# A change to a kernel

A Trainium2 kernel in Tile. Each change is traced through the code before it is run; then its result is given, and at the end why.

## The inputs

From the reference program:

~~~python
D_MODEL = 1024
BATCH = 1
SEQ = 512
DEPTH = 1
DEC_BATCH = 8
DEC_SEQ = 8
PAST_LEN = 2048
PAGE_SIZE = 128
N_META = 16
DA_HEADS = 4
DA_HEAD_DIM = 64
DA_QK_WIDTH = DA_HEADS * 2 * DA_HEAD_DIM
DA_V_WIDTH = DA_HEADS * 2 * DA_HEAD_DIM
Q_BLOCK = 128
GDN_HEADS = 4
GDN_DK = 128
GDN_DV = 128
GDN_K_WIDTH = GDN_HEADS * GDN_DK
GDN_V_WIDTH = GDN_HEADS * GDN_DV
GDN_QKV_WIDTH = 2 * GDN_K_WIDTH + GDN_V_WIDTH
GDN_CONV = 4
GDN_CHUNK = 64
D_FF = 2816
FFN_CONV = 3
RMS_EPS = 1e-6
IN_WIDTHS = (DA_QK_WIDTH, DA_QK_WIDTH, DA_V_WIDTH, GDN_QKV_WIDTH, GDN_V_WIDTH, GDN_HEADS, GDN_HEADS, D_MODEL, D_MODEL)
D_IN = sum(IN_WIDTHS)
SPLIT_POINTS = tuple(int(s) for s in np.cumsum(IN_WIDTHS)[:-1])
kernel_name = 'hybrid_diffattn_gdn_convffn_step'
~~~

The reference program's inputs, by name, type and shape:

~~~text
x_prompt: float32 [1, 512, 1024]
x_sample: float32 [8, 8, 1024]
cache_k: float32 [1, 160, 128, 4, 2, 64]
cache_v: float32 [1, 160, 128, 4, 128]
page_table: int32 [8, 16]
state_gdn: float32 [1, 8, 4, 128, 128]
state_gdn_conv: float32 [1, 8, 3, 1536]
state_ffn_conv: float32 [1, 8, 2, 2816]
meta_tokens: float32 [16, 1024]
ln_mix_pre: float32 [1, 1024]
ln_mix_post: float32 [1, 1024]
ln_ffn_pre: float32 [1, 1024]
ln_ffn_post: float32 [1, 1024]
w_in: float32 [1, 1024, 5640]
da_lambda_q1: float32 [1, 64]
da_lambda_k1: float32 [1, 64]
da_lambda_q2: float32 [1, 64]
da_lambda_k2: float32 [1, 64]
da_subln: float32 [1, 128]
gdn_conv_w: float32 [1, 4, 1536]
gdn_a_log: float32 [1, 4]
gdn_dt_bias: float32 [1, 4]
gdn_norm: float32 [1, 128]
w_branch_a: float32 [1, 512, 1024]
w_branch_b: float32 [1, 512, 1024]
w_out: float32 [1, 1024, 1024]
w_ffn_in: float32 [1, 1024, 5632]
ffn_conv_w: float32 [1, 3, 2816]
ffn_conv_b: float32 [1, 2816]
w_down: float32 [1, 2816, 1024]
~~~

## The kernel

This version passes the check below. Parts that the changes do not touch are left out, as marked.

~~~python
import math
from contextlib import ExitStack
import numpy as np
import concourse.bass as bass
import concourse.tile as tile
from concourse import mybir
F32 = mybir.dt.float32
F32R = mybir.dt.float32r
I32 = mybir.dt.int32
AF = mybir.ActivationFunctionType
ALU = mybir.AluOpType
AX = mybir.AxisListType
PSUM = bass.MemoryType.PSUM
D = 1024
SEQ = 512
NM = 16
NB = 8
TS = 8
# ... lines 19 to 22 left out
DFF = 2816
NF = DFF // 128
D_IN = 5640
EPS = 1e-6
LAM_INIT = 0.8 - 0.6 * math.exp(-0.3 * 0)
NEG = -1e30
NS = NB * TS
NQ = SEQ + NS + 2
NT = SEQ + NS + NM
CS = SEQ
# ... lines 33 to 36 left out
CHUNKS = tuple((128 * c, 128) for c in range(4)) + ((CS, NS + NM),)
# ... lines 38 to 41 left out
LEVELS = {128: tuple(n for n in (8, 16, 32) if n >= BASE), NTL: tuple(n for n in (8,) if n >= BASE)}
_CONST = {}
def _lay_out_constants():
# ... lines 45 to 61 left out
    same = blk[:, None] == blk[None, :]
# ... lines 63 to 84 left out
    sm = np.zeros((128, 2 * NB - 1, TS))
# ... lines 86 to 88 left out
    c0, c1 = np.zeros((128, 1)), np.zeros((128, 1))
    m0, m1 = np.zeros((128, 1)), np.zeros((128, 1))
    for h in range(H):
        for m in range(2):
            for e in range(2):
                for q in range(TS):
                    r = 32 * h + 16 * e + TS * m + q
                    sm[r] = NEG
                    sm[r, NB - 1 + e, : q + 1] = 0.0
                    sel[r, e, TS * h + q] = 1.0
                    (c0, c1)[m][r] = 1.0
# ... lines 100 to 105 left out
    put("sample_mask", sm)
# ... lines 107 to 109 left out
    for name, a in (("c0", c0), ("c1", c1), ("m0", m0), ("m1", m1)):
# ... lines 111 to 113 left out
DELAY = (
    13.61, 3.59, 0.94, 0.6, 6.0, 1.52, 1.66, 1.43, 1.32, 1.05, 0.93, 0.17, 26.0, 0.69, 0.9, 0.77,
    0.09, 0.85, 0.38, 2.28, 0.14, 0.6, 0.74, 2.36, 6.91, 0.77, 1.4, 5.18, 1.38, 1.46, 12.26,
)
KEYS = 2
CUT_S = 832
CUT_O = 512
MAKE_W = 70.0
WRAW, WLO = 3, 4
# ... lines 123 to 128 stand in the diff
MAIN_1 = 600.0
MAIN_2 = 1e9
REST_W = 165.0
class Body:
    BANKS = {"d": 2, "t": 3, "g": 2, "s": 1, "m": 1}
    def __init__(self, tc, ctx, a, o):
        self.tc, self.nc, self.ctx, self.a, self.o = tc, tc.nc, ctx, a, o
        self.n = 0
# ... lines 137 to 140 left out
    def pool(self, stack, name, bufs=1, space=None, side=None):
        kw = {"reuse_waits": "tile"}
        if space is not None:
            kw["space"] = space
        if side is not None:
            kw["side"] = side
        return stack.enter_context(self.tc.tile_pool(name=name, bufs=bufs, **kw))
    def t(self, pool, shape, tag, dt=F32, bufs=None):
        kw = {} if bufs is None else {"bufs": bufs}
        return pool.tile(list(shape), dt, tag=tag, name=self.name(tag), **kw)
# ... lines 151 to 153 left out
    def psd(self):
        self.turn = (self.turn + 1) % len(self.banks)
        return self.ps(self.banks[self.turn])
    def ps4(self, tag):
        return self.ps(tag).rearrange("p (k c) -> p k c", k=4)
# ... lines 159 to 161 left out
    def run(self):
        nc, ctx = self.nc, self.ctx
        self.cpool = self.pool(ctx, "cpool")
        self.wpool = self.pool(ctx, "wpool")
# ... lines 166 to 169 left out
        self.mhalf = self.t(self.cpool, [128, 32], "mhalf")
        nc.vector.memset(self.mhalf, -0.5)
        self.x2d = self.t(self.dram, [NQ, D], "x2d")
        self.psum = self.pool(ctx, "psum", space=PSUM)
        self.banks, self.turn = "d", 0
        with ExitStack() as sm:
            with ExitStack() as s1:
# ... lines 177 to 179 left out
                with ExitStack() as s2:
                    self.keep = self.pool(s2, "keep")
                    self.x = self.parts(self.pool(s2, "xpool"), "x", 8, HALF_T)
                    with ExitStack() as s:
                        first = self.embed(self.pool(s, "embed", 2, side="right"))
                    self.gproj = self.pool(s2, "gproj")
                    da = ExitStack()
                    dpool = self.pool(da, "da")
                    self.psum_m = self.pool(da, "psum_m", space=PSUM)
                    self.da_queries(dpool, first)
                    with ExitStack() as s:
                        tmp = self.pool(s, "gs", side="right")
# ... lines 192 to 197 stand in the diff
                        da.close()
                        self.chain = True
                        self.psum_g = self.pool(ctx, "psum_g", space=PSUM)
                        with ExitStack() as s:
# ... lines 202 to 207 stand in the diff
                        self.gates, self.gtpool = {}, self.pool(sm, "gates", side="right")
                        for i in range(16):
                            yield from self.gate(i)
                        while not self.spare:
                            yield None
# ... lines 213 to 221 stand in the diff
                key: tuple(self.t(fx, [128, 4, NC], f"f{p}{key}", F32R) for p in ("hi", "lo")) for key in ("11", "12", "21", "22")
            }
            for key in ("12", "22"):
# ... lines 225 to 231 stand in the diff
                self.ffn_out(self.pool(s1, "gh"), self.pool(s1, "fo"), self.pool(s1, "w3"))
    def mm(self, out, lhsT, rhs, **kw):
        n = math.prod(rhs.shape[1:])
        self.work += (1.68e-3 if lhsT.dtype == F32 and lhsT.shape[1] > 32 else 0.42e-3) * n
        return self.nc.tensor.matmul(out, lhsT, rhs, **kw).ins
    def drain(self, gen):
        for step in gen:
            if step is None:
                self.idle += 0.1
    def merge(self, *streams):
        live = [[g, total, 0.0, 0.0] for g, total in streams]
# ... lines 243 to 261 left out
    def load_w(self, src):
        n = src.shape[0] // 128
        raw = self.t(self.wpool, [128, 512], "wraw", bufs=WRAW)[:, : 128 * n].rearrange("p (k c) -> p k c", k=n)
        self.nc.sync.dma_start(raw, src.rearrange("(k p) c -> p k c", p=128))
        return raw
    def split(self, hi, lo, raw, eng=None):
        self.nc.scalar.copy(hi, raw)
        (eng or self.nc.vector).tensor_tensor(out=lo, in0=raw, in1=hi.bitcast(F32), op=ALU.subtract)
    def raw_w(self, src, c0, k0=0, nk=8):
        return [
            self.load_w(src[128 * (k0 + k) : 128 * (k0 + min(k + 4, nk)), c0 : c0 + 128]) for k in range(0, nk, 4)
        ]
    def split_w(self, raws, pool=None, eng=None):
        his, los = [], []
        pool = pool or self.wpool
        hi = self.t(pool, [128, 8, 128], "whi", F32R, bufs=2 if pool is self.wpool else 3)
        for j, raw in enumerate(raws):
            n = raw.shape[1]
            lo = self.t(pool, [128, 4, 128], "wlo", F32R, bufs=WLO if pool is self.wpool else 6)
            self.split(hi[:, 4 * j : 4 * j + n], lo[:, :n], raw, eng)
            his += [hi[:, 4 * j + i] for i in range(n)]
            los += [lo[:, i] for i in range(n)]
        return his, los
    def weight(self, src, c0, k0=0, nk=8, pool=None):
        return self.split_w(self.raw_w(src, c0, k0, nk), pool)
    def parts(self, pool, tag, nk, halves):
        return [
            (c0, *(self.t(pool, [128, nk, c1 - c0], f"{tag}{p}{c0}", F32R) for p in ("hi", "lo"))) for c0, c1 in halves
        ]
    def part(self, x, c):
        c0, hi, lo = [e for e in x if e[0] <= c[0]][-1]
        return hi[:, :, c[0] - c0 : c[1] - c0], lo[:, :, c[0] - c0 : c[1] - c0]
    def project(self, ps, w, x, c):
        nc = self.nc
        hi, lo = w
# ... lines 297 to 311 left out
        hi, lo = w
# ... lines 313 to 321 left out
    def rsqrt(self, dst, src, scale, eps, rows, n):
        nc = self.nc
        nc.vector.tensor_scalar(dst, src, scale, eps, op0=ALU.mult, op1=ALU.add)
        nc.gpsimd.tensor_tensor(out=dst, in0=dst, in1=self.mhalf[:rows, :n], op=ALU.pow)
    def lifted(self, out, in0, in1, cut):
        self.nc.gpsimd.tensor_tensor(out=out[:, cut:], in0=in0[:, cut:], in1=in1[:, cut:], op=ALU.mult)
    def inverse_root(self, dst, src, scale, add, tmp):
        nc = self.nc
        v, w, half = tmp
        nc.vector.tensor_scalar(v, src, scale, add, op0=ALU.mult, op1=ALU.add)
        nc.scalar.activation(w, v, AF.Sqrt)
        nc.vector.tensor_scalar(half, src, -0.5 * scale, -0.5 * add, op0=ALU.mult, op1=ALU.add)
        nc.vector.reciprocal(dst, w)
# ... lines 335 to 352 left out
    def embed(self, pool):
        nc, a = self.nc, self.a
        with ExitStack() as stack:
            psum = self.pool(stack, "psum_e", space=PSUM)
            lnb = self.t(psum, [128, D], "lnb", bufs=1)
            row = self.t(pool, [1, D], "row", bufs=1)
# ... lines 359 to 363 left out
    def embedded(self, pool, lnb, row, ones):
        nc, a = self.nc, self.a
        xs, raws = [], []
        for i in range(5):
            rows = 128 if i < 4 else NTL
            x = self.t(pool, [128, D], "x", bufs=5)
# ... lines 370 to 376 left out
            if i in (1, 3):
                raws.append(self.raw_w(a["w_in"][0], C_Q + 128 * len(raws)))
        def square(i):
            x, rows = xs[i]
            junk = self.t(pool, [128, D], "junk", bufs=1)
            ss = self.t(self.small, [128, 1], "ss", bufs=4)
            nc.scalar.activation(junk[:rows], x[:rows], AF.Square, accum_out=ss[:rows])
            r[i] = self.t(self.small, [128, 1], "r", bufs=4)
            self.rsqrt(r[i][:rows], ss[:rows], 1.0 / D, EPS, rows, 1)
        def scale(i):
            x, rows = xs[i]
            y[i] = self.t(pool, [128, D], "xs", bufs=3)
# ... lines 389 to 396 left out
        def product(i, fine=FINE):
            out = []
            yield from self.dense_steps(w[i], self.x, HALF_Q[0], out, fine)
            first.append((w[i], out))
        with self.tc.manual_schedule(engines=engines):
            for c in (0, 512, D):
                self.mm(lnb[:, c : c + 512] if c < D else self.ps("s"), ones, row[:, c % D : c % D + 512], start=True, stop=True)
# ... lines 404 to 412 left out
            self.drain(product(0))
# ... lines 414 to 418 left out
            steps = product(1, 4)
# ... lines 420 to 425 left out
    def to_transposed(self, xs, rows, hi, lo):
        for g in range(2):
            p = self.ps4("t")
# ... lines 429 to 431 left out
            self.split(hi[:, 4 * g : 4 * g + 4], lo[:, 4 * g : 4 * g + 4], p[:, :, :rows])
    def gdn_scalars(self, pool):
# ... lines 434 to 436 left out
        raw = self.t(pool, [128, 8, 8], "baw")
        nc.sync.dma_start(raw, w[:, C_BA : C_BA + 8].rearrange("(k p) c -> p k c", p=128))
# ... lines 439 to 442 left out
        hi = self.t(pool, [128, 8, 8], "bahi", F32R)
        lo = self.t(pool, [128, 8, 8], "balo", F32R)
        nc.vector.tensor_copy(hi, raw)
        nc.vector.tensor_tensor(out=lo, in0=raw, in1=hi.bitcast(F32), op=ALU.subtract)
# ... lines 447 to 452 left out
        for i, (c0, n) in enumerate(CHUNKS):
            self.transpose(p[:n, i, :], bat[:, c0 : c0 + n])
# ... lines 455 to 469 left out
        nc.gpsimd.tensor_tensor(
            out=sqb, in0=beta, in1=half, op=ALU.pow
# ... lines 472 to 484 left out
        w1 = tmp("gw1")
        nc.vector.tensor_scalar(w1, u, 1.0, None, op0=ALU.add)
        ln = tmp("gln")
        nc.scalar.activation(ln, w1, AF.Ln)
        d = tmp("gd")
        nc.vector.tensor_scalar(d, w1, -1.0, None, op0=ALU.add)
# ... lines 491 to 493 left out
        nc.vector.reciprocal(d, d)
# ... lines 495 to 600 left out
    def gdn_project(self, h, st):
# ... lines 602 to 606 left out
        st.update(q=q, kt=kt, vt=vt)
# ... lines 608 to 610 left out
        for part in (1, 0, 2):
            wt = self.weight(w, C_G + 512 * part + 128 * h)
# ... lines 613 to 622 left out
    def gdn_gate(self, h, z2):
        nc = self.nc
        wt = self.weight(self.a["w_in"][0], C_Z + 128 * h)
# ... lines 626 to 633 left out
    def gdn_chain(self, h, st):
# ... lines 635 to 661 left out
        rp = self.ps4("g")
# ... lines 663 to 675 left out
        ss = self.t(pool, [128, 2, 5], "gss")
        nc.vector.memset(ss, 1.0)
# ... lines 678 to 680 left out
        pk, pq, pv, pt = self.ps4("t"), self.ps4("t"), None, None
# ... lines 682 to 684 left out
        for i in range(4):
            nc.scalar.activation(junk, pk[:, i], AF.Square, accum_out=ss[:, 0, i : i + 1])
        for i in range(4):
            self.transpose(pq[:, i], q[:, 128 * i : 128 * i + 128])
            nc.scalar.activation(junk, pq[:, i], AF.Square, accum_out=ss[:, 1, i : i + 1])
        yield DELAY[2]
        pt = self.ps4("t")
# ... lines 692 to 694 left out
        for j in range(2):
            nc.scalar.activation(junk[:NTL], pt[:NTL, j], AF.Square, accum_out=ss[:NTL, j, 4:5])
        nc.vector.tensor_scalar(vn[:NTL, 4], pt[:NTL, 2], self.hsb[:NTL, 4, h : h + 1], None, op0=ALU.mult)
        yield DELAY[3]
        pv = self.ps4("t")
# ... lines 700 to 703 left out
        for e in range(2):
            self.rsqrt(rr[:, e], ss[:, e], 0.25, EPS, 128, 5)
# ... lines 706 to 718 left out
        p = self.ps4("t")
# ... lines 720 to 729 left out
        on = self.t(pool, [128, 5, 128], "on")
# ... lines 731 to 739 left out
        y, at = res["yt"], res["att"]
# ... lines 741 to 782 left out
        def states():
            for b4, vm in vms:
                hp = self.ps4("g")
# ... lines 786 to 820 left out
        self.rsqrt(f, so, 1.0 / 128, EPS, 128, 5)
# ... lines 822 to 828 left out
        p = self.ps4("t")
# ... lines 830 to 839 left out
    def gdn_base(self, kk, q, dec, res):
# ... lines 841 to 849 left out
        lt, at = dec["big_low"], dec["big_up"]
        def gram(rhs, m):
            gp = self.ps4("g")
# ... lines 853 to 892 left out
    def gdn_solve(self, res):
# ... lines 894 to 904 left out
        def product(out, lhsT, rhs):
            for i in range(4):
                self.mm(out[:, i], lhsT[:, i], rhs[:, i], start=True, stop=True)
# ... lines 908 to 917 left out
        cp = self.ps4("t")
# ... lines 919 to 924 left out
        for j, s in enumerate(LEVELS[128]):
            zp = self.ps4("g")[:, :, :w]
            product(zp, lm, c)
# ... lines 928 to 933 left out
            dp = self.ps4("g")[:, :, :w]
            product(dp, x, z)
# ... lines 936 to 944 left out
            tp = self.ps4("t")
# ... lines 946 to 952 left out
        zp = self.ps4("g")
# ... lines 954 to 957 left out
        tp = self.ps4("t")
# ... lines 959 to 962 left out
        dp = self.ps4("g")
# ... lines 964 to 996 left out
    def da_queries(self, pool, first):
# ... lines 998 to 1008 left out
        for h in range(H):
            wt, out = first[h] if h < len(first) else (self.weight(w, C_Q + 128 * h), [])
# ... lines 1011 to 1014 left out
            for m in range(2):
                r = slice(64 * m, 64 * m + 64)
                new = pb[r, CS - b0 : CM - b0].rearrange("p (i e t) -> p i e t", e=2, t=TS)
                for e in range(2):
                    c0 = 16 * e + 8 * m
                    nc.vector.tensor_scalar(
                        self.qb[r, :, h].rearrange("p (i e) c -> p i e c", e=2)[:, :, e, c0 : c0 + 8], new[:, :, e],
# ... lines 1022 to 1050 left out
    def da_keys(self, pool, h, res):
        nc, a, o = self.nc, self.a, self.o
        w = a["w_in"][0]
        for part, c0 in ((0, C_K), (1, C_V)):
            wt = self.weight(w, c0 + 128 * h)
# ... lines 1056 to 1068 left out
            p1 = self.ps4("t")
# ... lines 1070 to 1154 left out
    def prompt_attention(self, pool, h, st):
        nc = self.nc
        on = self.t(pool, [128, 4, 128], "on", bufs=1)
# ... lines 1158 to 1160 left out
        tp = self.ps4("t")
# ... lines 1162 to 1164 left out
    def prompt_rows(self, pool, h, st, on, order):
# ... lines 1166 to 1168 left out
        for i in order:
# ... lines 1170 to 1186 left out
            for s, mx in zip(pr, mxs):
                nm = self.t(self.keep, [128, 1], "nm", bufs=4)
                nc.vector.tensor_scalar(nm, mx[:, 1:2], -1.0, None, op0=ALU.mult)
                sm = self.t(self.keep, [128, 1], "sm", bufs=4)
                nc.scalar.activation(s[:, :n], s[:, :n], AF.Exp, bias=nm, accum_out=sm)
                rc = self.t(self.keep, [128, 1], "rc", bufs=4)
                nc.vector.reciprocal(rc, sm)
# ... lines 1194 to 1203 left out
            tp = self.ps4("t")
# ... lines 1205 to 1218 left out
    def head_norm(self, pool, on):
        nc = self.nc
        rows, nh = on.shape[0], on.shape[1]
        ss = self.t(self.keep, [128, 4], "hss", bufs=2)[:rows, :nh]
        junk = self.t(pool, [128, 128], "hjunk", bufs=1)
        for h in range(nh):
            nc.scalar.activation(junk[:rows], on[:, h], AF.Square, accum_out=ss[:, h : h + 1])
        self.rsqrt(ss, ss, 1.0 / 128, EPS, rows, nh)
        for h in range(nh):
            nc.vector.scalar_tensor_tensor(
                out=on[:, h], in0=on[:, h], scalar=ss[:, h : h + 1], in1=self.sub[:rows], op0=ALU.mult, op1=ALU.mult
            )
    def sample_attention(self, pool):
# ... lines 1232 to 1239 left out
        def entry(cache, i):
            tag = cache is ck, i // 4
            if tag not in entries:
                with ExitStack() as s:
# ... lines 1244 to 1258 left out
        for pr in range(NB // 2):
# ... lines 1260 to 1263 left out
            for g in range(4):
                sp = self.ps("s")
                for u in range(2):
                    kts = []
                    for e in range(2):
                        kp = pages(ck, [(2 * pr + e) * NPG + 4 * g + 2 * u + j for j in range(2)])
                        kt = self.t(pool, [128, H, 256], "KT", bufs=4)
                        for j in range(2):
                            tp = self.ps4("t")
# ... lines 1273 to 1295 left out
            c0 = TS * (NB - 1 - 2 * pr)
            self.score(S[:, PAST:], sp[:, :NS], self.c("sample_mask")[:, c0 : c0 + NS], -3e38, mx[:, 4:5])
# ... lines 1298 to 1312 left out
            for g in range(4):
                tp = self.ps4("t")
# ... lines 1315 to 1338 left out
            if pr % 2:
# ... lines 1340 to 1343 left out
                c0 = CS + 32 * (pr // 2)
                for h in range(H):
                    nc.vector.tensor_copy(
                        self.oa[:, h, c0 : c0 + 32].rearrange("p (b q) -> p b q", b=4),
                        tp[:, :128].rearrange("p (b h q) -> p b h q", b=4, h=H)[:, :, h],
                    )
    def soft(self, S, mx, kind):
# ... lines 1351 to 1353 left out
        sm = self.t(self.keep, [128, 1], "sm", bufs=4)
        nc.scalar.activation(S, S, AF.Exp, bias=nm, accum_out=sm)
        rs = self.t(self.keep, [128, 1], "rc", bufs=4)
        nc.vector.reciprocal(rs, sm)
# ... lines 1358 to 1360 left out
    def gate(self, i):
        m, j = divmod(i, 2)
        th = self.t(self.gtpool, [128, NQ], "gt", bufs=18)
        wt = self.weight(self.a["w_in"][0], self.GATES[j][0] + 128 * m)
# ... lines 1365 to 1371 left out
    def branch(self, m, j, x, half):
        th, p = self.gates[2 * m + j], self.psd()[:, : half[1] - half[0]]
        if half[0] == 0:
            self.wbranch = self.weight(self.a[self.GATES[j][1]][0], 128 * m, nk=4)
        whi, wlo = self.wbranch
        for h in range(H):
# ... lines 1378 to 1380 left out
            self.mm(p, wlo[h], xhi, start=False, stop=h == H - 1)
        th = th[:, half[0] : half[1]]
        self.nc.vector.scalar_tensor_tensor(out=th, in0=th, scalar=1.0, in1=p, op0=ALU.add, op1=ALU.mult)
    def branch_a(self):
        room = [(self.gproj, tag, n) for tag, n in (("kt", 1), ("vt", 1), ("pre", 2), ("pre", 2), ("cy", 1))]
        room += [(self.gproj, "q", 2), (self.gproj, "q", 2), (self.keep, "qb", 1)]
        x = []
        for h in range(H):
            hi, lo = (self.t(pool, [128, NQ], tag, F32R, bufs=n) for pool, tag, n in room[2 * h : 2 * h + 2])
            self.split(hi, lo, self.oa[:, h])
            x.append((hi, lo))
        yield 2.0
        for m in range(8):
# ... lines 1394 to 1399 stand in the diff
            hi, lo = (self.t(pool, [128, NQ], f"b{part}{h}", F32R) for part in ("hi", "lo"))
# ... lines 1401 to 1407 stand in the diff
            for half in HALF_Q:
                self.branch(m, 0, self.bparts, half)
            yb, ya = self.gates.pop(2 * m), self.gates.pop(2 * m + 1)
            nc.vector.tensor_tensor(out=ya, in0=ya, in1=yb, op=ALU.add)
# ... lines 1412 to 1419 stand in the diff
    def load_wout(self, wo, half, q):
        hi, lo = wo
        sl = slice(128 * q, 128 * q + 128)
        for k in (0, 4):
            raw = self.load_w(self.a["w_out"][0][128 * k : 128 * k + 512, 512 * half + 128 * q : 512 * half + 128 * q + 128])
            self.split(hi[:, k : k + 4, sl], lo[:, k : k + 4, sl], raw)
    def out_proj(self, pool, wo0, swo, sm):
        nc, a, f = self.nc, self.a, self.f
        wo = (wo0, self.wout_tiles(pool, 1))
        for q in range(4):
            self.load_wout(wo[1], 1, q)
        lnp = self.t(pool, [128, D], "lnpost")
        nc.scalar.dma_start(lnp, a["ln_mix_post"][0].partition_broadcast(128))
        lnf = self.t(pool, [128, D], "lnf")
# ... lines 1434 to 1440 stand in the diff
            for k in range(8):
                mh, ml = (e[:, c0 : c0 + n] for e in self.mixed[k])
# ... lines 1443 to 1448 stand in the diff
                sums[i] = self.t(self.small, [128, 2], "oss", bufs=3)
            nc.scalar.activation(ojunk[:n, :512], p[:n], AF.Square, accum_out=sums[i][:n, g : g + 1])
            sl = slice(512 * g, 512 * g + 512)
            nc.vector.tensor_tensor(out=ys[i][:n, sl], in0=p[:n], in1=lnp[:n, sl], op=ALU.mult)
        def finish(i):
            c0, n = self.TILES[i]
            x = self.t(pool, [128, D], "xr", bufs=2)
            if i == 0:
                nc.sync.dma_start(x[0:64], a["x_sample"].rearrange("b t d -> (b t) d"))
                nc.sync.dma_start(x[64:66], a["meta_tokens"][14:16])
            else:
                nc.sync.dma_start(x, a["x_prompt"][0, c0 : c0 + 128])
            ss = sums.pop(i)
            s1 = self.t(self.small, [128, 1], "oss1", bufs=2)
            nc.vector.tensor_tensor(out=s1[:n], in0=ss[:n, 0:1], in1=ss[:n, 1:2], op=ALU.add)
            r = self.t(self.small, [128, 1], "or", bufs=2)
            self.rsqrt(r[:n], s1[:n], 1.0 / D, 4 * EPS, n, 1)
            xs = ys[i]
            self.scaled_sum(x[:n], xs[:n], r[:n], x[:n], CUT_S)
            nc.sync.dma_start(self.x2d[c0 : c0 + n], x[:n])
            s2 = self.t(self.small, [128, 1], "ss", bufs=4)
            nc.scalar.activation(ojunk[:n], x[:n], AF.Square, accum_out=s2[:n])
            self.lifted(xs[:n], x[:n], lnf[:n], CUT_O)
# ... lines 1472 to 1482 stand in the diff
                    ps.append(p)
            c = 128 * ((i - 1) % 2) + 34
            c = slice(c, c + 128)
            def put():
                for g, p in enumerate(ps):
                    if i:
                        self.put_f(g, i > 2, c, p)
                    else:
                        self.put_f(g, 0, slice(32, 34), p[:, :, NS : NS + 2])
                        for half in range(2):
                            self.put_f(g, half, slice(0, 32), p[:, :, 32 * half : 32 * half + 32])
            if i < 4:
                put()
            def sums():
                r1, r2 = (r[:, :, c] for r in self.r12)
                h11, l11 = (e.bitcast(F32)[:, :, c] for e in f["11"])
                nc.vector.tensor_tensor(out=r1, in0=ps[0], in1=h11, op=ALU.subtract)
                nc.vector.tensor_tensor(out=r1, in0=r1, in1=l11, op=ALU.subtract)
                nc.vector.tensor_tensor(out=r2, in0=ps[1], in1=r1, op=ALU.subtract)
            return sums if i < 4 else (put, sums)
        def first(c0):
            w, ps = self.weight(a["w_ffn_in"][0], c0), self.psd()[:, :NC]
            return w, ps, self.plain(ps, w, 0)
        product(0, 0)
        n = self.TILES[0][1]
        warm = self.t(self.small, [128, 1], "oss1", bufs=2)
        nc.scalar.activation(warm[:n], sums[0][:n, 0:1], AF.Gelu_apprx_tanh)
        product(1, 0)
        product(2, 0)
        product(0, 1)
# ... lines 1513 to 1523 stand in the diff
        turn_consts = self.ffn_consts()
        self.r12 = [self.t(self.ftpool, [128, 4, NC], tag) for tag in ("fhit4", "flot4")]
        turn(2, ends[4, 0])
        product(3, 1)
        finish(3)
        product(4, 1)
        finish(4)
        g0 = first(DFF)
        turn(3, g0[2])()
        u0 = first(0)
# ... lines 1534 to 1542 stand in the diff
            xhi, xlo = (u[:, k % 4] for u in self.f[f"{k // 4 + 1}{half + 1}"])
            self.mm(ps, his[k], xhi, start=k == 0, stop=False)
            self.mm(ps, his[k], xlo, start=False, stop=False)
            end = self.mm(ps, los[k], xhi, start=False, stop=k == 7)
        return end
    def block_t(self, part, j):
        return self.t(self.ftpool, [128, 4, NC], f"f{part}t{j}", F32R)
    def put_f(self, g, half, c, p):
        hi, lo = self.f[f"{g + 1}{half + 1}"]
        self.split(hi[:, :, c], lo[:, :, c], p)
    def sums(self, gx):
# ... lines 1554 to 1583 left out
        for j, r in ((1, r1), (2, r2)):
            hi, lo = self.f[f"t{j}"] = tuple(self.block_t(p, j) for p in ("hi", "lo"))
            for e in range(2):
                ks = slice(2 * e, 2 * e + 2)
                self.split(hi[:, ks], lo[:, ks], r[:, ks])
            yield
        for j in (4, 3):
            hi, lo = self.f[f"t{j}"] = tuple(self.block_t(p, j) for p in ("hi", "lo"))
            for e in range(2):
                ks = slice(2 * e, 2 * e + 2)
                self.split(hi[:, ks], lo[:, ks], r34.pop(0))
        yield
    def ffn_consts(self):
        nc, a = self.nc, self.a
        self.fw = fw = self.t(self.gtpool, [128, NF, 20], "fw", bufs=1)
        rows = []
        for tag, k0, k1 in (("fhit1", 0, 9), ("flot1", 9, 18), ("fhit2", 18, NF)):
            t = self.t(self.ftpool, [128, 4 * NC], tag)[:, : 128 * (k1 - k0)]
# ... lines 1602 to 1606 left out
        def turn():
            p = self.ps("t")[:, : NF * 20].rearrange("p (k c) -> p k c", k=NF)
            for k in range(NF):
                self.transpose(p[:, k], rows[k])
            nc.vector.tensor_copy(fw, p)
        return turn
    def ffn_in(self, firsts, sf, gx):
        nc, a, o = self.nc, self.a, self.o
        w = a["w_ffn_in"][0]
        w7 = self.pool(sf, "w7")
        pool = self.pool(sf, "fi")
        gfs = [
            self.t(self.gtpool, [128, NQ], "gt", bufs=18) if m < 18 else None
# ... lines 1620 to 1625 left out
        def weights_g(st):
            hi, lo = self.split_w(st["raw"])
            st["11"], st["12"] = (hi[:4], lo[:4]), (hi[4:], lo[4:])
        def loads(m):
            st, raw = {"m": m}, []
            for k in (0, 512):
                t = self.t(w7, [128, 4, 128], "raw", bufs=4)
# ... lines 1633 to 1635 left out
                raw.append(t)
            st["rawu"] = raw
            st["raw"] = self.raw_w(w, DFF + 128 * m)
            return st
        def combine(st, key, x, y, op, eng=nc.gpsimd):
            t = self.t(w7, [128, 4, 128], "sw", bufs=3)
            eng.tensor_tensor(out=t, in0=x, in1=y, op=op)
            st["r" + key] = t
        def divide(st, key, src=None):
            hi, lo = (self.t(w7, [128, 4, 128], tag, F32R, bufs=n) for tag, n in (("hw", 6), ("lw", 6)))
            self.split(hi, lo, st["r" + key] if src is None else src)
            st[key] = four(hi, lo)
        def weights_s(st):
            (a11, a12), (a21, a22) = st["raw"], st["rawu"]
# ... lines 1650 to 1656 left out
        def product(ps, wt, x, first):
            hi, lo = wt
            xhi, xlo = x
            for k in range(4):
                kw = {} if first else {"skip_group_check": True}
                self.mm(ps, hi[k], xhi[:, k], start=first and k == 0, stop=False, **kw)
                self.mm(ps, hi[k], xlo[:, k], start=False, stop=False, **kw)
                self.mm(ps, lo[k], xhi[:, k], start=False, stop=k == 3, **kw)
# ... lines 1665 to 1668 left out
        def add_g(st, half, ps, t):
# ... lines 1670 to 1675 left out
            ss = lambda u: u[:, 0:32].rearrange("p (b t) -> p b t", b=4)
            nc.vector.tensor_tensor(out=sv[:, 4 * half : 4 * half + 4, 2:10], in0=ss(ps), in1=ss(t), op=ALU.add)
        def begin(st):
            st["pre"] = self.t(pool, [128, 514 + 80], "fpre", bufs=2)
        def p1(st):
            begin(st)
            st["A"] = self.ps("t")[:, :NC]
            product(st["A"], st["11"], f["11"], True)
            st["p1"] = saved(st["A"], "p1")
        def p2(st):
            ps = self.ps("d")[:, :NC]
            product(ps, st["12"], f["21"], True)
            add_g(st, 0, ps, st["p1"])
        def p3(st):
            product(st["C"], st["s4"], f["22"], False)
        def p5(st):
            st["C"] = self.ps("g")[:, :NC]
            product(st["C"], st["s1"], f["t1"], True)
            st["p5"] = saved(st["C"], "p5")
        def p6(st):
            product(st["A"], st["s2"], f["t2"], False)
# ... lines 1697 to 1730 left out
        def p7(st):
            product(st["A"], st["s3"], f["t3"], False)
            nc.vector.tensor_tensor(out=st["p5"], in0=st["A"], in1=st["p5"], op=ALU.add)
            times(nc.gpsimd, st, 1, st["p5"])
        def p4(st):
            product(st["A"], st["22"], f["t4"], False)
            times(nc.vector, st, 0, st["A"])
        def store():
# ... lines 1739 to 1742 left out
            self.transpose(tp[: 18 * n, :128], tails)
            rows = self.t(pool, [18 * TAILS, 128], "ftailT", bufs=1)
            nc.scalar.copy(rows[: 18 * n], tp[: 18 * n, :128])
            sl = slice(128 * m, 128 * (m + n))
            nc.gpsimd.dma_start(
                o["new_ffn_conv_prompt"][0, 0, :, sl].rearrange("r (m c) -> r m c", c=128), rows[0 : 2 * n]
            )
            nc.gpsimd.dma_start(
# ... lines 1751 to 1767 stand in the diff
            nc.scalar.copy(pre[:, 258 * half : 258 + 256 * half], ps[:, 32 + 2 * half :])
            nc.scalar.copy(
                sv[:, 4 * half : 4 * half + 4, 2:10], ps[:, 0:32].rearrange("p (b t) -> p b t", b=4)
            )
        def plain_g(st, half):
            if not half:
                st["wg"] = plain_w(DFF, st["m"])
                begin(st)
            ps = self.psd()[:, :NC]
            self.plain(ps, st["wg"], half)
# ... lines 1778 to 1784 stand in the diff
            return end
        def plain_end(st):
            for half in range(2):
                times(nc.vector, st, half, st.pop(("u", half)))
# ... lines 1789 to 1795 stand in the diff
        st["u", 0] = u
        plain_g(sts[1], 0)
        end = plain_u(sts[1], 0)
        more()
        sums = self.sums(gx)
        next(sums)
        with self.tc.issue_after(end):
            plain_g(st, 1)
            conv(st)
# ... lines 1805 to 1807 left out
        st = sts[1]
        with self.tc.issue_after(end):
# ... lines 1810 to 1815 left out
        for st in sts[2:]:
# ... lines 1817 to 1863 left out
    def divide_gf(self, m, hi=None):
        hi = self.room.pop(0) if hi is None else hi
        if m == 0:
            lo = self.room.pop(0)
        elif m <= 18:
            lo = self.t(self.gtpool, [128, NQ], "gt", F32R, bufs=18)[:, : SEQ + NS]
# ... lines 1870 to 1872 left out
        if m < 7:
            self.split(hi, lo, gf[:, : SEQ + NS])
        else:
            self.split(hi[:, :SEQ], lo[:, :SEQ], gf[:, :SEQ])
            self.split(self.gs[:, m, :NS], self.gs[:, m, NS:], gf[:, SEQ : SEQ + NS])
        self.ghi.append(hi)
        self.glo.append(lo)
    def ffn_out(self, gh, pool, w3):
# ... lines 1881 to 1883 left out
            if m < 7:
                for j, e in enumerate((self.ghi[m], self.glo[m])):
                    nc.scalar.copy(self.gs[:, m, NS * j : NS * j + NS], e.bitcast(F32)[:, SEQ : SEQ + NS])
            if 7 <= m < 14:
                self.divide_gf(m, self.t(gh, [128, SEQ + NS], f"gh{m}", F32R))
            if 14 <= m < NF:
                self.divide_gf(m)
        lnb = self.t(pool, [128, D], "lnfp")
        nc.scalar.dma_start(lnb, a["ln_ffn_post"][0].partition_broadcast(128))
# ... lines 1893 to 1898 stand in the diff
            n, c0 = (128, 128 * i) if i < 4 else (NS, SEQ)
            x2s[i] = self.t(pool, [128, D], "x2", bufs=3)
            nc.sync.dma_start(x2s[i][:n], self.x2d[c0 : c0 + n])
        def weights(k0, nk, h, tile_pool=None):
            out = []
            for k in range(k0, k0 + nk, 2):
                w = tile_pool or self.wpool
                hi = self.t(w, [128, 8, 128], "whi", F32R, bufs=3 if tile_pool else 2)
                for e in range(2):
                    raw = self.t(self.wpool, [128, 512], "wraw", bufs=WRAW)
                    nc.sync.dma_start(raw, a["w_down"][0][128 * (k + e) : 128 * (k + e) + 128, 512 * h : 512 * h + 512])
                    lo = self.t(w, [128, 4, 128], "wlo", F32R, bufs=6 if tile_pool else WLO)
                    whi, wlo = hi[:, 4 * e : 4 * e + 4].rearrange("p j c -> p (j c)"), lo.rearrange("p j c -> p (j c)")
                    self.split(whi, wlo, raw)
                    out.append((whi, wlo))
            return out
        def product(p, k, i, w, c=slice(0, 512)):
            whi, wlo = (e[:, c] for e in w)
            first, last = k == 0, k == NF - 1
            if i == 4:
                self.mm(p, self.gs[:, k], whi, start=first, stop=False)
                self.mm(p, self.gs[:, k], wlo, start=False, stop=last)
                return
            t = slice(128 * i, 128 * i + 128)
            gh, gl = self.ghi[k][:, t], self.glo[k][:, t]
            self.mm(p, gh, whi, start=first, stop=False)
            self.mm(p, gh, wlo, start=False, stop=False)
            self.mm(p, gl, whi, start=False, stop=last)
        def take(p, i, c, col):
            n = 128 if i < 4 else NS
            if i == 4:
                other = self.t(self.wpool, [128, 512], "wraw", bufs=WRAW)[:NS]
                nc.scalar.copy(other, p[NS:])
                nc.vector.tensor_tensor(out=other, in0=p[:NS], in1=other, op=ALU.add)
                p = other
            nc.scalar.activation(junk[:n, : c.stop - c.start], p[:n], AF.Square, accum_out=ss[:n, i, col : col + 1])
            def times():
                nc.vector.tensor_tensor(out=yn[:n, i, c], in0=p[:n], in1=lnb[:n, c], op=ALU.mult)
            return times
# ... lines 1938 to 1952 stand in the diff
                ds = slice(512 * j, 512 * j + 512)
                nc.vector.scalar_tensor_tensor(
                    out=yn[:n, i, ds], in0=yn[:n, i, ds], scalar=r[:n], in1=x2s[i][:n, ds], op0=ALU.mult, op1=ALU.add
                )
                (nc.sync if j else nc.scalar).dma_start(dst[:, ds], yn[:n, i, ds])
        order = (4, 0, 1, 2, 3)
        whole = slice(0, 512)
        banks = {i: self.ps(tag) for i, tag in zip(order, "dttdg")}
# ... lines 1961 to 1967 left out
        for k0 in range(0, NF, 2):
            ws, w2 = w2, []
            for k, w in enumerate(ws, k0):
                for i in order:
                    product(banks[i], k, i, w)
# ... lines 1973 to 1980 left out
        banks = {i: (self.ps(tag),) for i, tag in zip(order, "sgtd")}
        banks[3] = tuple(self.ps("t")[:, :256] for _ in range(2))
# ... lines 1983 to 1986 left out
        for k0 in range(0, KT, 2):
            for k, w in enumerate(weights(k0, 2, 1) if k0 else w2, k0):
                for i in order:
                    for p, c in zip(banks[i], cols[i]):
                        product(p, k, i, w, c)
        for i in order:
            for j, (p, c) in enumerate(zip(banks[i], cols[i])):
                for k, w in enumerate(rest, KT):
                    product(p, k, i, w, c)
# ... lines 1996 to 2006 left out
def body(tc, a, o):
    with ExitStack() as ctx:
        Body(tc, ctx, a, o).run()
_INS = [
# ... lines 2011 to 2013 left out
    "w_branch_b", "w_out", "w_ffn_in", "ffn_conv_w", "ffn_conv_b", "w_down",
]
_OUTS = [
    ("y_prompt", (1, SEQ, D)), ("y_sample", (NB, TS, D)),
# ... lines 2018 to 2023 left out
def kernel(**inputs):
# ... lines 2025 to 2037 left out
    return tuple(r.results[0][f"out_{name}"] for name, _ in _OUTS)
~~~

## The check

Each version is built for the chip and then run in the instruction-level simulator with its race detector on. The run must end, and the outputs must be finite and agree with the reference within bounds. A version can fail by a data race, a semaphore race, a deadlock, NaN or inf, wrong values, a read of memory that it has not written, or a refusal by the build. The simulator fills memory that was never written with NaN and refuses most reads of bytes that still belong to an earlier tile. Tile gives a tile its slot at its first write; tiles of one tag take their slots in the order in which the code first writes them, while other ready work may be reordered; a deadlock over slots is found when the kernel is built.

## Change 1, to the kernel above

~~~diff
--- before.py
+++ after.py
@@ -123,6 +123,7 @@
 LOADS_AHEAD = 5
 NC = 290
 PLAIN = 3
+MID = 3
 KT = 16
 TAILS = 4
 FINE = 8
@@ -192,6 +193,7 @@
                         self.gdn_scalars(tmp)
                         self.gdn_consts(tmp)
                     self.news = self.chain = self.spare = False
+                    swo, self.wo0, self.wo_next = ExitStack(), [], 0
                     def main():
                         head = {}
                         yield from self.da_main(dpool, self.gdn_project(0, head))
@@ -202,6 +204,7 @@
                             self.gpool = self.pool(s, "gpool")
                             yield from self.gdn(head)
                         yield from self.mix_parts(self.pool(s2, "mix"))
+                        self.wo0 += self.wout_tiles(self.pool(swo, "wo0", side="right"), 0)
                     def rest():
                         with ExitStack() as s:
                             yield from self.sample_attention(self.pool(s, "sa", side="right"))
@@ -213,9 +216,7 @@
                         yield from self.branch_a()
                     self.drain(self.merge((main(), lambda: MAIN_2 if self.chain else MAIN_1), (rest(), REST_W)))
                     self.banks = "ggsttdd"
-                    swo = ExitStack()
-                    wo0 = self.wout_tiles(self.pool(swo, "wo0", side="right"), 0)
-                    self.mix(wo0)
+                    self.mix()
             sf = ctx.enter_context(ExitStack())
             fx = self.pool(sf, "fx")
             self.f = {
@@ -225,7 +226,7 @@
                 for e in self.f[key]:
                     nc.scalar.copy(e[:, :, 32:34], self.c("zero").unsqueeze(2).to_broadcast([128, 4, 2]))
             with ExitStack() as s:
-                firsts = self.out_proj(self.pool(s, "wout"), wo0, swo, sm)
+                firsts = self.out_proj(self.pool(s, "wout"), self.wo0, swo, sm)
             self.ffn_in(firsts, sf, self.pool(sm, "gx", side="right"))
             sf.close()
             with ExitStack() as s1:
@@ -1394,6 +1395,7 @@
             for half in HALF_Q:
                 self.branch(m, 1, x, half)
                 yield 0.0
+            self.wout_ahead()
     def mix_parts(self, pool):
         self.bparts = []
         for h in range(H):
@@ -1401,7 +1403,11 @@
             self.split(hi, lo, self.ob[:, h])
             self.bparts.append((hi, lo))
         yield 2.0
-    def mix(self, wo0):
+    def wout_ahead(self):
+        if self.wo0 and self.wo_next < 4:
+            self.load_wout(self.wo0, 0, self.wo_next)
+            self.wo_next += 1
+    def mix(self):
         nc = self.nc
         self.mixed = []
         for m in range(8):
@@ -1412,8 +1418,8 @@
             hi, lo = (self.t(self.gtpool, [128, NQ], "gt", F32R, bufs=18) for _ in range(2))
             self.split(hi, lo, ya)
             self.mixed.append((hi, lo))
-            if 2 <= m < 6:
-                self.load_wout(wo0, 0, m - 2)
+            if m >= 2:
+                self.wout_ahead()
     TILES = ((CS, NS + 2), (0, 128), (128, 128), (256, 128), (384, 128))
     def wout_tiles(self, pool, half):
         return tuple(self.t(pool, [128, 8, 512], f"ow{part}{half}", F32R) for part in ("hi", "lo"))
@@ -1434,7 +1440,7 @@
         nc.scalar.dma_start(lnf, a["ln_ffn_pre"][0].partition_broadcast(128))
         ojunk = self.t(pool, [128, D], "ojunk", mybir.dt.bfloat16)
         ys, sums, ends = {}, {}, {}
-        def product(i, g):
+        def product(i, g, between=None):
             c0, n = self.TILES[i]
             whi, wlo = wo[g]
             p = self.psd()
@@ -1443,6 +1449,8 @@
                 self.mm(p[:n], mh, whi[:, k], start=k == 0, stop=False)
                 self.mm(p[:n], mh, wlo[:, k], start=False, stop=False)
                 end = self.mm(p[:n], ml, whi[:, k], start=False, stop=k == 7)
+                if between and k == MID:
+                    turn(between[0], end, between[1])
             ends[i, g] = end
             if g == 0:
                 ys[i] = self.t(pool, [128, D], "y", bufs=3)
@@ -1472,11 +1480,11 @@
             r = self.t(self.small, [128, 1], "r", bufs=4)
             self.rsqrt(r[:n], s2[:n], 1.0 / D, EPS, n, 1)
             self.scaled(xs[:n], x[:n], r[:n], lnf[:n], CUT_O)
-        def turn(i, end):
+        def turn(i, end, tag="t"):
             n, xs, ps = self.TILES[i][1], ys.pop(i), []
             with self.tc.issue_after(end):
                 for g in range(2):
-                    p = self.ps4("t")
+                    p = self.ps4(tag)
                     for k in range(4):
                         ch = 4 * g + k
                         self.transpose(p[:, k, :n], xs[:n, 128 * ch : 128 * ch + 128])
@@ -1513,11 +1521,9 @@
         finish(0)
         product(1, 1)
         finish(1)
-        product(2, 1)
+        product(2, 1, (0, "t"))
         finish(2)
-        turn(0, ends[2, 1])
-        product(3, 0)
-        turn(1, ends[3, 0])
+        product(3, 0, (1, "t"))
         product(4, 0)
         swo.close()
         self.ftpool = self.pool(sm, "ft", side="right")
@@ -1534,9 +1540,15 @@
         w1 = [self.t(self.ftpool, [128, 8, 128], tag, F32R) for tag in ("fhit3", "flot3")]
         for k, raw in zip((0, 4), self.raw_w(a["w_ffn_in"][0], DFF + 128)):
             self.split(*(e[:, k : k + 4] for e in w1), raw)
+        hi, los = self.t(self.ftpool, [128, 8, 128], "flot2", F32R), []
+        for k, raw in zip((0, 4), self.raw_w(a["w_ffn_in"][0], 128)):
+            lo = self.t(self.gtpool, [128, 4, 128], "gt", F32R, bufs=18)
+            self.split(hi[:, k : k + 4], lo, raw)
+            los += [lo[:, j] for j in range(4)]
+        w1 = tuple([e[:, k] for k in range(8)] for e in w1), ([hi[:, k] for k in range(8)], los)
         with self.tc.issue_after(u0[2]):
             turn_consts()
-        return g0, u0, tuple([e[:, k] for k in range(8)] for e in w1), turn(4, u0[2])
+        return g0, u0, w1, turn(4, u0[2])
     def plain(self, ps, w, half):
         his, los = w
         for k in range(8):
@@ -1751,17 +1763,7 @@
                 o["new_ffn_conv_sample"][0, :, :, sl].rearrange("b j (m c) -> (b j) m c", c=128), rows[2 * n : 18 * n]
             )
         def plain_w(c0, m):
-            if m == 1 and c0:
-                return w1
-            if m != 1:
-                return self.weight(w, c0 + 128 * m)
-            his, los = [], []
-            for raw in self.raw_w(w, c0 + 128 * m):
-                hi, lo = (self.t(w7, [128, 4, 128], tag, F32R, bufs=n) for tag, n in (("hw", 6), ("lw", 6)))
-                self.split(hi, lo, raw)
-                his += [hi[:, k] for k in range(4)]
-                los += [lo[:, k] for k in range(4)]
-            return his, los
+            return w1[0 if c0 else 1] if m == 1 else self.weight(w, c0 + 128 * m)
         def copy_g(st, half, ps):
             pre = st["pre"]
             sv = pre[:, 514:].rearrange("p (b j) -> p b j", b=NB)
@@ -1778,7 +1780,7 @@
             copy_g(st, half, ps)
         def plain_u(st, half):
             if not half:
-                st["wu"] = st.get("wu") or plain_w(0, st["m"])
+                st["wu"] = plain_w(0, st["m"])
             ps = self.psd()[:, :NC]
             end = self.plain(ps, st["wu"], half)
             st["u", half] = ps
@@ -1789,7 +1791,6 @@
         sts, waiting = [{"m": m} for m in range(PLAIN)], []
         st = sts[0]
         (st["wg"], ps, _), (st["wu"], u, _), w1, (put, more) = firsts
-        sts[1]["wu"] = plain_w(0, 1)
         put()
         begin(st)
         copy_g(st, 0, ps)
@@ -1893,6 +1894,8 @@
         yn = self.t(pool, [128, 5, D], "yn")
         ss = self.t(pool, [128, 5, 4], "yss")
         nc.vector.memset(ss, 0.0)
+        roots = [self.t(pool, [128, 5], f"yroot{j}") for j in range(3)]
+        nc.scalar.activation(roots[1], ss[:, :, 0], AF.Sqrt)
         junk = self.t(pool, [128, 512], "yjunk", mybir.dt.bfloat16)
         x2s = {}
         def load(i):
@@ -1938,15 +1941,19 @@
         def known(i):
             s = self.t(self.small, [128, 1], "ss", bufs=4)
             nc.vector.tensor_reduce(s, ss[:, i, 0:2], axis=AX.X, op=ALU.add)
-            nc.vector.tensor_scalar(s, s, 1.0 / D, EPS, op0=ALU.mult, op1=ALU.add)
+            nc.vector.tensor_scalar(s, s, 0.25 / D, 0.25 * EPS, op0=ALU.mult, op1=ALU.add)
             return s
         def finish(i, s, times):
             n = 128 if i < 4 else NS
             r = self.t(self.small, [128, 1], "r", bufs=4)
+            v, w, u = (e[:n, i : i + 1] for e in roots)
             nc.vector.scalar_tensor_tensor(
-                out=r[:n], in0=ss[:n, i, 2:3], scalar=1.0 / D, in1=s[:n], op0=ALU.mult, op1=ALU.add
+                out=v, in0=ss[:n, i, 2:3], scalar=0.25 / D, in1=s[:n], op0=ALU.mult, op1=ALU.add
             )
-            nc.gpsimd.tensor_tensor(out=r[:n], in0=r[:n], in1=self.mhalf[:n, :1], op=ALU.pow)
+            nc.scalar.activation(w, v, AF.Sqrt)
+            nc.vector.reciprocal(u, w)
+            nc.vector.scalar_tensor_tensor(out=v, in0=v, scalar=u, in1=w, op0=ALU.mult, op1=ALU.add)
+            nc.vector.reciprocal(r[:n], v)
             times()
             dst = o["y_prompt"][0, 128 * i : 128 * i + 128] if i < 4 else o["y_sample"].rearrange("b t d -> (b t) d")
             for j in range(2):
~~~

### Trace

1. Diff in order.
   - `MID = 3` is a new constant.
   - `run`: `swo`, `self.wo0` and `self.wo_next` are made before the streams. `main` opens the right-side pool "wo0" and adds two [128, 8, 512] tiles at its end.
   - `branch_a` and `mix` call `wout_ahead`, which uses tag "wraw" and the wo0 columns.
   - `product` in `out_proj` gets `between`, which calls `turn` after k == 3. `turn` gets `tag`.
   - A weight moves to tag "flot2" of `ftpool` and to two "gt" tiles. `w1` becomes a pair, and `plain_w` and `plain_u` follow.
   - `ffn_out`: three [128, 5] "yroot" tiles, and the GpSimd pow becomes Sqrt, reciprocals and one correction.

2. wo0 names. `self.wo0 += self.wout_tiles(...)` extends a list with the two tiles, and `hi, lo = wo` in `load_wout` unpacks two. `wout_ahead` tests `self.wo0`, so nothing is written before the tiles exist. Are all four quarters written? `mix` calls it for m = 2..7, six times, so `wo_next` reaches 4 even if `branch_a` did none. If `branch_a` did some, the guard `self.wo_next < 4` stops repeats. `product` in `out_proj` reads whi only after that. Closed.

3. Pool order on the right side. Before, wo0 was opened after both streams. Now it opens when `main` ends, with `rest` possibly live. If `rest` were still in "sa", wo0 would stand above a pool that closes first. If `rest` has opened "gates" in `sm`, wo0 stands above it, and `swo.close()` precedes "ft", as before. Which holds turns on the merge rule at lines 243 to 261, which are left out. The printed numbers give `rest` a share of 165 against 600 during all of `da_main`, and it also has the yielded delays of the gdn chain to fill. `sample_attention` comes first in `rest`, ahead of sixteen gates. Nothing printed shows it outlasting `main`.

4. Space at that point. By then `da` and `gpool` are closed, while `keep`, `xpool`, `gproj`, `mix` and "gates" are open. The old code opened wo0 with this same set, since it stood inside `s1` and `s2`. With "sa" closed, the sum does not change.

5. Loads inside `branch_a`. `load_wout` takes two "wraw" tiles per quarter, each read by its own `split` right after the load. `branch` holds "whi" and "wlo", which are other tags. No slot waits on a later reader.

6. `turn` inside an accumulation group. Which bank does the group hold? `self.banks = "ggsttdd"` follows a stretch with one letter, so `turn` is 0. `mix` makes 8 × 2 = 16 psd calls, so the index is 16 mod 7 = 2. Then product(0,0) takes index 3, t; (1,0) 4, t; (2,0) 5, d; (0,1) 6, d; (1,1) 0, g; (2,1) 1, g; (3,0) 2, s. The two products with `between` sit in "g" and "s", and `turn` asks for two of the three "t" banks. Earlier "t" tiles, (0,0) and (1,0), were evacuated by code already written. No circular wait for a slot arises.

7. Does the transpose disturb the open group? The PSUM page of the Trainium skill says that a first matmul clears bits over its own bank and the written quadrants only. The transposes write other banks, so the group's remaining 12 matmuls (k = 4..7) still accumulate. `ffn_out` likewise keeps five groups open in turn.

8. Data for those transposes. turn(0) reads `ys[0]` after finish(0), which is written before product(2, 1). turn(1) reads `ys[1]` after finish(1), before product(3, 0). Tag "y" has three slots. ys[3] is made after product(3,0)'s loop, so turn(0)'s read of ys[0] is already in the code; ys[4] waits on ys[1], read inside product(3,0). finish(0) and finish(1) depend on products that end earlier. No cycle. The `put` inside writes the same `self.f` slices as before; its consumers come later.

9. Python scope. `turn` is defined after `product` in the same function, and is called later. `end` is the instruction just issued, so `issue_after` has a legal argument. ends[4, 0] is still filled before its use.

10. "flot2". `ffn_consts` uses fhit1, flot1 and fhit2; `r12` uses fhit4 and flot4; the first weight pair uses fhit3 and flot3. So flot2 is free until `sums` writes the lo block of j = 2. The weight needs 8 × 128 × 4 = 4096 bytes, and the block 4 × 290 × 4 = 4640 bytes, so the slot size is unchanged. Could block t2 wait for ever on this weight? Its release needs `plain_u(sts[1], 1)`, which stands near lines 1810 to 1815, left out. That matmul needs the weight, f tiles and a psd bank, not t2. Other ready work may go ahead of a blocked first write. The printed lines show no cycle.

11. The two "gt" tiles. NQ is 578, so a slot holds 2312 bytes and a tile here 2048. After `mix`, 16 mixed tiles are live of 18 slots, so two are free. In rotation, the gates and mixed tiles are numbers 0 to 31; the new ones are 32 and 33, slots 14 and 15, last held by gates 14 and 15 and then by nothing. Then gfs[0] is number 34, slot 16, held by mixed tile 16, whose last reader is product(4, 1). gfs[16] lands on slot 14 and waits for `sts[1]`'s second half, long before channel 16. Closed.

12. `w1`. The right side is evaluated before the name is rebound, so w1[0] is the gate half (8 his, 8 los) and w1[1] the other: 8 slices of hi, and 2 × 4 los. `plain_w(DFF, 1)` takes index 0, `plain_w(0, 1)` index 1. `plain_u` for sts[0] is begun outside and its wu comes from `firsts`; only half 0 reassigns it. The removed `sts[1]["wu"]` has no other printed reader.

13. `finish` in `ffn_out`. v = 0.25·ss2/D + s with s = 0.25·(sum/D + EPS), so v = (mean + EPS)/4. w ≈ √v and u = 1/w. Then v·u + w = 2√v to second order, that is √(mean + EPS). The reciprocal gives the old r, with the square root's error corrected. Is scalar `u` legal? It is a [n, 1] fp32 operand in SBUF, and all operands start at partition 0. Column i of each root is separate, and rows :n are written before they are read.

14. The early `activation(roots[1], ss[:, :, 0], AF.Sqrt)` reads zeros from the memset and writes [128, 5]. sqrt(0) is 0 and is overwritten before any reciprocal. `known` writes all 128 rows of `s`. The ScalarE page of the Trainium skill bounds sqrt error loosely, and step 13's correction absorbs that.

15. Weighing. No step found a certain fault. The riskiest new access is the flot2 and "gt" weight read by `plain_u(sts[1], ·)`; it is closed by the split that writes it in `out_proj` and by slots free at that time. What stays open is the pool order of step 3, which depends on unprinted merge lines. The forecast is a pass.

Verdict before the run: it passes the check (chance of passing: 80 in 100).

### Result

The version passed the check. It also gave the right result on a Trainium2 chip.

## Why change 1 passed

A near version deadlocked:

~~~text
DeadlockException: Deadlock detected!
Tile wlo_1834_9855 (needed by I-9857, InstTensorTensor from kernel.py::269) is waiting for a slot of tag 'wlo' of pool 'wpool' (bufs=4); all of that tag's slots are held by wlo_1816_9756, wlo_1817_9759, wlo_1824_9809, wlo_1825_9812.
Tile wraw_1877_10146 (needed by I-10147, InstDMACopy from kernel.py::265) is waiting for a slot of tag 'wraw' of pool 'wpool' (bufs=3); all of that tag's slots are held by wraw_1832_9851, wraw_1833_9853, wraw_1876_10144.
Tile whi_1878_10148 (needed by I-10150, InstTensorCopy from kernel.py::268) is waiting for a slot of tag 'whi' of pool 'wpool' (bufs=2); all of that tag's slots are held by whi_1815_9755, whi_1823_9808.
[cut]
~~~

From that version to this one (the hunks that bear on the fault; 14 others are left out):

~~~diff
--- before.py
+++ after.py
@@ -1537,5 +1543,5 @@
         hi, los = self.t(self.ftpool, [128, 8, 128], "flot2", F32R), []
         for k, raw in zip((0, 4), self.raw_w(a["w_ffn_in"][0], 128)):
-            lo = self.t(self.wpool, [128, 4, 128], "wlo", F32R, bufs=WLO)
+            lo = self.t(self.gtpool, [128, 4, 128], "gt", F32R, bufs=18)
             self.split(hi[:, k : k + 4], lo, raw)
             los += [lo[:, j] for j in range(4)]
~~~

The change makes a fourth weight while `g0`, `u0` and w1[0] are still live: w1[1], now made in `out_proj` and first read by `end = plain_u(sts[1], 0)`. Its low halves are the fragile place.

In the near version they came from `wpool` with tag "wlo" and `bufs=WLO`, that is 4. `g0` and `u0` each take two "wlo" tiles, which fills all four: wlo_1816, 1817, 1824 and 1825 are these by the running numbers in the names: `split_w` makes one "whi" and then two "wlo" tiles, and whi_1815 and whi_1823 stand right before the two pairs. The `g0` pair cannot free first. `plain_g(st, 1)`, the second half of the `g0` weight, stands under `with self.tc.issue_after(end)`, and `end` reads w1[1]. So wlo_1834, needed by the `tensor_tensor` in `split`, waits for a slot whose release waits for wlo_1834. The message shows wlo_1834 waiting and the four holders; the edge back to w1[1] is read from the code. The second-half reader of `u0` stands in lines left out, so for its pair only the message shows that the slots stay held. The held whi_1815 and whi_1823 are the matching high halves, and the "wraw" wait behind wraw_1832 and wraw_1833 likely follows from the same block.

This version takes `lo = self.t(self.gtpool, [128, 4, 128], "gt", F32R, bufs=18)`. After `mix` pops the last gates, 16 mixed tiles hold slots, so two of 18 are free, exactly the two tiles needed. The high half takes "flot2", idle until `sums`. The deciding rule, a tile needs a slot at its first write, is stated in the check, and the message names the writing instruction that waits; the code gives the counts.

The trace in hindsight. The forecast was right. Step 11 decided it: 16 live mixed tiles of 18 leave two slots, and 34 + 16 = 50 puts gfs[16] on slot 14 as counted, if slots rotate. The trace did not ask why "wlo" would have failed, though its free-slot count closes that risk. Step 3 rested on the left-out merge lines and a guess about relative progress; step 10 rested on the left-out lines around `plain_u(sts[1], 1)`. The passing build settles both for this schedule: the right-side pools nest, and no slot cycle involves "flot2". The chip result supports step 13's arithmetic, which recounts to the square root of mean plus EPS.

To carry over. When a weight is prepared earlier so that it overlaps others still live, count the slots of its tag held by those others, and check whether their last readers are ordered behind the new weight's first use, as by `issue_after(end)` here.
